# A change to a kernel

A Trainium2 kernel in Tile for eight cores. Each change is traced through the code before it is run; then its result is given, and at the end why.

## The inputs

From the reference program:

~~~python
D_MODEL = 1024
BATCH = 1
SEQ = 1024
DEPTH = 1
GRID_W = 64
CTX_LEN = 256
N_MIXERS = 2
M_HEADS = 4
M_DV = D_MODEL // M_HEADS
M_DK = M_DV // 2
M_CHUNK = 128
M_PROJ = 2 * M_HEADS * M_DK + 2 * M_HEADS * M_DV + 4 * M_HEADS
F_GROUPS = 8
F_GROUP_DIM = D_MODEL // F_GROUPS
FFN_DIM = 2816
CONV_W = 3
EPS = 1e-6
kernel_name = "hybrid_mlstm_fourier_dit_block"
_drawn_inputs = setup_float32
def setup_float32(seed: int = 0) -> dict:
    key = jax.random.key(0)
    ks = jax.random.split(key, 24)
    D, F = D_MODEL, FFN_DIM
    NA = (DEPTH + N_MIXERS - 1) // N_MIXERS
    NB = DEPTH // N_MIXERS
    nrm = jax.random.normal
    x = nrm(ks[0], (BATCH, SEQ, D), jnp.float32)
    c = nrm(ks[1], (BATCH, D), jnp.float32)
    ctx = nrm(ks[2], (BATCH, CTX_LEN, D), jnp.float32)
    c_ctx = nrm(ks[3], (D,), jnp.float32)
    ada_w = nrm(ks[4], (DEPTH, D, 6 * D), jnp.float32) * D ** -0.5
    ada_b = 0.02 * nrm(ks[5], (DEPTH, 6 * D), jnp.float32)
    pre_mix_g = 1.0 + 0.05 * nrm(ks[6], (DEPTH, D), jnp.float32)
    post_mix_g = 1.0 + 0.05 * nrm(ks[7], (DEPTH, D), jnp.float32)
    pre_ffn_g = 1.0 + 0.05 * nrm(ks[8], (DEPTH, D), jnp.float32)
    post_ffn_g = 1.0 + 0.05 * nrm(ks[9], (DEPTH, D), jnp.float32)
    ffn_up_w = nrm(ks[10], (DEPTH, D, 2 * F), jnp.float32) * D ** -0.5
    ffn_conv_w = nrm(ks[11], (DEPTH, CONV_W, F), jnp.float32) * CONV_W ** -0.5
    ffn_conv_b = 0.02 * nrm(ks[12], (DEPTH, F), jnp.float32)
    ffn_down_w = nrm(ks[13], (DEPTH, F, D), jnp.float32) * F ** -0.5
    m_in_w = nrm(ks[14], (NA, D, M_PROJ), jnp.float32) * D ** -0.5
    lin_b = 0.02 * nrm(ks[15], (NA, M_PROJ - 4 * M_HEADS), jnp.float32)
    f_base = jnp.linspace(3.0, 6.0, M_HEADS, dtype=jnp.float32)
    gn = 0.1 * nrm(ks[16], (NA, 4, M_HEADS), jnp.float32)
    gate_b = gn + jnp.stack([jnp.zeros_like(f_base), f_base, jnp.zeros_like(f_base), f_base])[None]
    m_in_b = jnp.concatenate([lin_b, gate_b.reshape(NA, 4 * M_HEADS)], axis=-1)
    m_norm_g = 1.0 + 0.05 * nrm(ks[17], (NA, M_HEADS * M_DV), jnp.float32)
    m_out_w = nrm(ks[18], (NA, M_HEADS * M_DV, D), jnp.float32) * (M_HEADS * M_DV) ** -0.5
    f_out_w = nrm(ks[19], (NB, D, D), jnp.float32) * D ** -0.5
    f_out_b = 0.02 * nrm(ks[20], (NB, D), jnp.float32)
    return {"x": x, "c": c, "ctx": ctx, "c_ctx": c_ctx,
            "ada_w": ada_w, "ada_b": ada_b,
            "pre_mix_g": pre_mix_g, "post_mix_g": post_mix_g,
            "pre_ffn_g": pre_ffn_g, "post_ffn_g": post_ffn_g,
            "ffn_up_w": ffn_up_w, "ffn_conv_w": ffn_conv_w, "ffn_conv_b": ffn_conv_b,
            "ffn_down_w": ffn_down_w,
            "m_in_w": m_in_w, "m_in_b": m_in_b, "m_norm_g": m_norm_g, "m_out_w": m_out_w,
            "f_out_w": f_out_w, "f_out_b": f_out_b}
def setup_float32(seed=0):
    import zlib
    import numpy as np
    out = dict(_drawn_inputs(seed))
    spreads = {}
    factors = {'ffn_conv_b': 7.751}
    for name, (base, spread) in spreads.items():
        noise = np.random.default_rng([zlib.crc32(name.encode()), seed]).standard_normal(out[name].shape)
        drawn = base * np.exp(spread * noise) if base else spread * noise
        out[name] = __import__('jax').numpy.asarray(drawn.astype(out[name].dtype))
    for name, factor in factors.items():
        out[name] = (out[name] * factor).astype(out[name].dtype)
    return out
def setup_inputs():
    return {k: jnp.asarray(v).astype(jnp.bfloat16) for k, v in setup_float32(0).items()}
~~~

## The kernel

This version passes the check below.

~~~python
import concourse.bass as bass
from concourse import libnrt, mybir
AX = ("core_a", "core_b", "hbm")
BF = mybir.dt.bfloat16
F32 = mybir.dt.float32
ACT = mybir.ActivationFunctionType
ALU = mybir.AluOpType
AXX = mybir.AxisListType.X
EPS = 1e-6
NEG = -1e30
def input_shard_spec():
    return {
        "c": (None, AX),
        "c_ctx": (AX,),
        "ada_w": (None, AX, None),
    }
def kernel(tc, ins, outs):
    nc = tc.nc
    out = outs[0]
    class Ordered:
        def __init__(self, engine):
            self.engine = engine
        def __getattr__(self, name):
            call = getattr(self.engine, name)
            def run(*args, **kw):
                done = call(*args, **kw)
                if hasattr(done, "ins"):
                    tc.keep_in_program_order(done)
                return done
            return run
    V, S, G, T, Y = (Ordered(e) for e in (nc.vector, nc.scalar, nc.gpsimd, nc.tensor, nc.sync))
    ds = bass.ds
    x, ctx = ins["x"], ins["ctx"]
    w_in, b_in = ins["m_in_w"], ins["m_in_b"]
    with tc.sbuf_pool(name="sb", bufs=1) as sb, tc.sbuf_pool(name="wk", bufs=4) as wk, tc.psum_pool(
        name="ps", bufs=6
    ) as psp, tc.psum_pool(name="pacc", bufs=1) as pacc:
        def ps(shape, dtype=F32):
            return psp.tile(shape, dtype, name="ps", tag="ps")
        def st(shape, dtype, name, tag=None):
            return sb.tile(shape, dtype, name=name, tag=tag or name)
        sync_dep = mybir.DependencyInfo(mybir.DependencyClass.Sync, mybir.DependencyReason.DATA)
        def after(ins_, first):
            tc.add_manual_dep(ins_.ins, first.ins.name, sync_dep, reason="hold")
            return ins_
        c2 = st([128, 2], BF, "c2")
        S.dma_start(out=c2[:, 0:1], in_=ins["c"][0].unsqueeze(1))
        S.dma_start(out=c2[:, 1:2], in_=ins["c_ctx"][:].unsqueeze(1))
        adaw = st([128, 6144], BF, "adaw")
        Y.dma_start(out=adaw[:, 0:2048], in_=ins["ada_w"][0, :, 0:2048])
        def rows(ap):
            return ap.rearrange("(a b) -> a b", b=128)
        vr = st([56, 128], BF, "vr")
        S.dma_start(out=vr[0:48, :], in_=rows(ins["ada_b"][0]))
        S.dma_start(out=vr[48:56, :], in_=rows(ins["pre_mix_g"][0]))
        S.preload_act_table_set("natural_log_exp_and_others")
        idf = st([128, 128], F32, "idf")
        G.memset(idf[:], 1.0)
        G.affine_select(out=idf[:], in_=idf[:], compare_op=ALU.is_equal, fill=0.0, base=0, pattern=[[-1, 128]], channel_multiplier=1)
        idb = st([128, 128], BF, "idb")
        G.tensor_copy(idb[:], idf[:])
        nidb = st([128, 128], BF, "nidb")
        onesf = st([128, 128], F32, "onesf")
        V.memset(onesf[:], 1.0)
        onesb = st([1, 128], BF, "onesb")
        V.memset(onesb[:], 1.0)
        mhalf = st([128, 6], F32, "mhalf")
        G.memset(mhalf[:], -0.5)
        stk = st([128, 3, 128], F32, "stk")
        V.memset(stk[:], 1.0)
        for a in range(3):
            sgn = 1 if a != 1 else -1
            G.affine_select(out=stk[:, a, :], in_=stk[:, a, :], compare_op=ALU.is_ge, fill=0.0, base=0, pattern=[[sgn, 128]], channel_multiplier=-sgn)
        G.tensor_scalar_mul(nidb[:], idf[:], -1.0)
        pid = nc.partition_id()
        hd = pid // 2
        par = pid % 2
        partner = hd * 2 + par * (-1) + 1
        xx = [st([128, 2, 2, 1024], BF, f"xx{n}", tag=f"w{n}") for n in range(3)]
        xt = [xx[i // 2][:, 0, i % 2] for i in range(6)]
        xs = [xx[i // 2][:, 1, i % 2] for i in range(6)]
        for i in range(4):
            Y.dma_start(
                out=xt[2 + i], in_=x[0, ds(128 * i + par * (512 + 128 * (3 - 2 * i)), 128), :]
            )
        for i in range(2):
            Y.dma_start(out=xt[i], in_=ctx[0, ds(128 * i + par * (128 * (1 - 2 * i)), 128), :])
        vr1 = st([28, 128], BF, "vr1")
        vr2 = st([88, 128], BF, "vr2")
        w3 = w_in[0].rearrange("(k p) n -> p k n", p=128)
        gw16 = st([128, 8, 16], BF, "gw16")
        wkk = st([128, 8, 128], BF, "wkk")
        wq = st([128, 8, 128], BF, "wq")
        wv = st([128, 8, 260], BF, "wv")
        wo = st([128, 8, 256], BF, "wo")
        Y.dma_start(out=gw16[:], in_=w3[:, :, 3072:3088])
        for h in range(2):
            Y.dma_start(out=wv[:, 4 * h : 4 * h + 4, 0:256], in_=w3[:, 4 * h : 4 * h + 4, ds(hd * 256 + 1024, 256)])
        brow = st([1, 516], BF, "brow")
        b16 = st([1, 16], BF, "b16")
        Y.dma_start(out=b16[:], in_=b_in[0:1, 3072:3088])
        Y.dma_start(out=brow[:, 0:256], in_=b_in[0:1, ds(hd * 256 + 1024, 256)])
        Y.dma_start(out=brow[:, 260:516], in_=b_in[0:1, ds(hd * 256 + 2048, 256)])
        Y.dma_start(out=vr1[26:27, :], in_=b_in[0:1, ds(hd * 128, 128)])
        Y.dma_start(out=vr1[27:28, :], in_=b_in[0:1, ds(hd * 128 + 512, 128)])
        for row, name in [(0, "pre_ffn_g"), (8, "post_mix_g"), (16, "post_ffn_g")]:
            Y.dma_start(out=vr1[row : row + 8, :], in_=rows(ins[name][0]))
        Y.dma_start(out=vr1[24:26, :], in_=rows(ins["m_norm_g"][0, ds(hd * 256, 256)]))
        tri = st([128, 2, 128], F32, "tri")
        msk = st([128, 2, 128], BF, "msk")
        G.tensor_copy(tri[:], stk[:, ds(par, 2), :])
        G.tensor_scalar(out=msk[:], in0=tri[:], scalar1=-1.0, scalar2=-NEG, op0=ALU.add, op1=ALU.mult)
        vv = st([128, 6, 257], BF, "vv")
        V.memset(vv[:, :, 256:257], 1.0)
        ex = st([128, 12], F32, "ex")
        V.memset(ex[:], 0.0)
        rm = st([128, 12], F32, "rm")
        V.memset(rm[:, 0:1], 0.0)
        V.memset(rm[:, 7:8], NEG)
        sq = st([128, 4, 3], F32, "sq")
        V.memset(sq[:], 0.0)
        def rsq(o, i, scale):
            G.tensor_scalar(out=o, in0=i, scalar1=scale, scalar2=EPS, op0=ALU.mult, op1=ALU.add)
            G.tensor_tensor(o, o, mhalf[:, 0 : o.shape[1]], op=ALU.pow)
        epsc = st([128, 1], F32, "epsc")
        V.memset(epsc[:], EPS)
        def rsa(o, i, scale):
            S.activation(o, i, ACT.Ln, scale=scale, bias=epsc[:])
            return S.activation(o, o, ACT.Exp, scale=-0.5)
        wout = [st([128, 4, 1024], BF, f"wout{i}", tag=f"w{9 + i}") for i in range(2)]
        xr = st([128, 1024], BF, "xr")
        u3 = ins["ffn_up_w"][0].rearrange("(k p) n -> p k n", p=128)
        d3 = ins["ffn_down_w"][0].rearrange("(f p) n -> p f n", p=128)
        pieces = [("u", q) for q in range(6)] + [("d", 0)]
        for g in (3, 4):
            pieces += [("u", 2 * g), ("u", 2 * g + 1), ("d", g - 2)]
        pieces += [("u", 10), ("d", 3), ("d", 4), ("d", 5)]
        slots = [f"w{i}" for i in (0, 1, 2, 3, 4, 5, 6, 7, 8, 9, 10, 0, 1, 2, 3, 4, 5)]
        fw = {}
        def load(n, gate=None):
            kind, q = pieces[n]
            t = st([128, 4096], BF, f"fw{n}", tag=slots[n])
            if kind == "u":
                v = t[:].rearrange("p (a k n) -> p a k n", a=2, k=8)
                d = [Y.dma_start(out=v[:, a], in_=u3[:, :, a * 2816 + q * 256 : a * 2816 + q * 256 + 256]) for a in range(2)]
            else:
                v = t[:].rearrange("p (f n) -> p f n", n=1024)
                d = [
                    Y.dma_start(out=v[:, 2 * h : 2 * h + 2], in_=d3[:, 4 * q + 2 * h : 4 * q + 2 * h + 2, :])
                    for h in range(2 if q < 5 else 1)
                ]
            if gate is not None:
                for i in d:
                    after(i, gate)
            fw[(kind, q)] = v
        adas = st([128, 96], F32, "adas")
        adr1 = st([128, 8, 32], F32, "adr1")
        adr2 = st([128, 8, 64], F32, "adr2")
        mx = st([128, 2], F32, "mx")
        mall = st([128, 8, 2], F32, "mall")
        stx = st([128, 258], BF, "stx")
        stall = st([128, 8, 258], BF, "stall")
        yT = st([128, 2, 512], BF, "yT")
        yall = st([128, 2, 8, 64], BF, "yall")
        V.memset(stx[:, 257:258], 0.0)
        fin = [st([128, 512], BF, f"fin{h}") for h in range(2)]
        fa = [st([128, 8, 512], BF, f"fa{h}") for h in range(2)]
        with tc.collective(
            replica_groups=[list(range(8))],
            shared_outs=[adr1[:], adr2[:], mall[:], stall[:], yall[:], fa[0][:], fa[1][:]],
            sems=7,
        ) as cc:
            sems = list(cc.sems)
            def bcast(o, i, **kw):
                s = sems.pop(0)
                inc = cc.remote_dma_broadcast_einops(o, i, remote_sem=s, **kw)
                tc.keep_in_program_order(cc.last_trigger)
                cc.wait_inc(s, inc, acquire=[o])
            ce = st([128, 2], F32, "ce")
            S.activation(ce[:], c2[:], ACT.Exp, scale=-1.0)
            V.tensor_scalar_add(ce[:], ce[:], 1.0)
            V.reciprocal(ce[:], ce[:])
            csil = st([128, 2], BF, "csil")
            V.tensor_tensor(csil[:], c2[:], ce[:], op=ALU.mult)
            pv = pacc.tile([128, 56], BF, name="pv", tag="acc0")
            T.transpose(pv[:], vr[:], idb[0:56, 0:56])
            vt = st([128, 84], F32, "vt")
            S.copy(vt[:, 0:56], pv[:])
            pa = ps([128, 32])
            for ct in range(16):
                T.matmul(pa[:, 2 * ct : 2 * ct + 2], lhsT=adaw[:, ct * 128 : (ct + 1) * 128], rhs=csil[:], start=True, stop=True)
            b16v = b16[:].rearrange("p (g h) -> p g h", h=4)
            G.tensor_copy(brow[:, 256:258].unsqueeze(2), b16v[:, ds(par * 2, 2), ds(hd, 1)])
            G.tensor_copy(brow[:, 258:260].unsqueeze(2), b16v[:, ds(par * (-2) + 2, 2), ds(hd, 1)])
            ad1 = V.tensor_copy(adas[:, 0:32], pa[:, 0:32])
            bcast(adr1[:], adas[:, 0:32], repeat="R p f -> S p R f")
            def held(**kw):
                after(Y.dma_start(**kw), ad1)
            held(out=wq[:], in_=w3[:, :, ds(hd * 128, 128)])
            held(out=wkk[:], in_=w3[:, :, ds(hd * 128 + 512, 128)])
            held(out=wo[:], in_=w3[:, :, ds(hd * 256 + 2048, 256)])
            held(out=vr2[0:66, :], in_=ins["ffn_conv_w"][0].rearrange("j (a b) -> (j a) b", b=128))
            held(out=vr2[66:88, :], in_=rows(ins["ffn_conv_b"][0]))
            wo3 = ins["m_out_w"][0].rearrange("(k p) n -> p k n", p=128)
            for i in range(2):
                held(out=wout[i][:], in_=wo3[:, 4 * i : 4 * i + 4, :])
            held(out=adaw[:, 2048:6144], in_=ins["ada_w"][0, :, 2048:6144])
            held(out=xr[0:64, :], in_=x[0, ds(pid * 64, 64), :])
            held(out=xr[64:128, :], in_=x[0, ds(hd * (-128) + par * 64 + 896, 64), :])
            for n in range(3):
                load(n, ad1)
            bb = st([128, 260], F32, "bb")
            def warm(n, rhs):
                p = ps([128, 512])
                for _ in range(n):
                    T.matmul(p[:, 0 : rhs.shape[1]], lhsT=idb[:], rhs=rhs, start=True, stop=True)
            warm(24, nidb[:])
            ss = st([128, 6], F32, "ss")
            rs = st([128, 6], F32, "rs")
            junk = st([128, 1024], BF, "junk")
            junk2 = st([128, 1024], BF, "junk2")
            def square(i, act):
                if act:
                    S.activation(junk[:], xt[i], ACT.Square, accum_out=ss[:, i : i + 1])
                else:
                    V.scalar_tensor_tensor(junk2[:], in0=xt[i], scalar=1.0, in1=xt[i], op0=ALU.mult, op1=ALU.mult, accum_out=ss[:, i : i + 1])
            dg = st([128, 6, 128], BF, "dg")
            def diags(lo):
                for i in (lo, lo + 1):
                    V.tensor_scalar_mul(dg[:, i, :], idb[:], rs[:, i : i + 1])
            def turn(o, i, k):
                T.matmul(o, lhsT=xt[i][:, k * 128 : (k + 1) * 128], rhs=dg[:, i, :], start=True, stop=True)
            def affine(o, i, a, b, act):
                if act:
                    return S.activation(o, i, ACT.Identity, scale=a, bias=b)
                else:
                    return V.tensor_scalar(out=o, in0=i, scalar1=a, scalar2=b, op0=ALU.mult, op1=ALU.add)
            hxT = st([128, 8, 768], BF, "hxT")
            mod = st([128, 48, 2], F32, "mod")
            B1 = st([128, 8, 2], F32, "B1")
            ng = st([128, 2], F32, "ng")
            A1 = st([128, 8, 2], F32, "A1")
            square(2, True)
            square(3, False)
            square(4, True)
            rsa(rs[:, 2:4], ss[:, 2:4], 1.0 / 1024)
            square(5, False)
            rsa(rs[:, 4:6], ss[:, 4:6], 1.0 / 1024)
            diags(2)
            diags(4)
            kk = (0, 2, 1, 3, 4, 6, 5, 7)
            ptx = {k: ps([128, 512]) for k in kk[:6]}
            for k in kk[6:]:
                ptx[k] = pacc.tile([128, 512], F32, name="ptx", tag=f"acc{kk.index(k) % 2}")
            for i in range(4):
                for k in kk:
                    turn(ptx[k][:, i * 128 : (i + 1) * 128], 2 + i, k)
            V.tensor_reduce(out=mod[:, 0:16, :].rearrange("p a b -> p (a b)"), in_=adr1[:].rearrange("p r f -> p f r"), axis=AXX, op=ALU.add)
            for j in range(2):
                V.tensor_tensor(A1[:, :, j], mod[:, 8:16, j], vt[:, 8:16], op=ALU.add)
                V.scalar_tensor_tensor(A1[:, :, j], in0=A1[:, :, j], scalar=1.0, in1=vt[:, 48:56], op0=ALU.add, op1=ALU.mult)
                V.tensor_tensor(B1[:, :, j], mod[:, 0:8, j], vt[:, 0:8], op=ALU.add)
            for k in kk:
                affine(hxT[:, k, 256:768], ptx[k][:], A1[:, k, 0:1], B1[:, k, 0:1], k // 2 % 2)
            square(0, True)
            square(1, False)
            rsa(rs[:, 0:2], ss[:, 0:2], 1.0 / 1024)
            diags(0)
            gwv = gw16[:].rearrange("p k (g h) -> p k g h", h=4)
            G.tensor_copy(wv[:, :, 256:258].unsqueeze(3), gwv[:, :, ds(par * 2, 2), ds(hd, 1)])
            G.tensor_copy(wv[:, :, 258:260].unsqueeze(3), gwv[:, :, ds(par * (-2) + 2, 2), ds(hd, 1)])
            lz = st([128, 2, 10], F32, "lz")
            li, z = lz[:, 0], lz[:, 1]
            def vmm(p, i, k):
                T.matmul(p[:], lhsT=hxT[:, k, i * 128 : (i + 1) * 128], rhs=wv[:, k, :], start=(k == 0), stop=(k == 7))
            def vevac(p, i):
                V.tensor_tensor(lz[:, :, i], p[:, 256:258], bb[:, 256:258], op=ALU.add)
                if i >= 2:
                    V.tensor_tensor(lz[:, :, 11 - i], p[:, 258:260], bb[:, 258:260], op=ALU.add)
                V.tensor_tensor(vv[:, i, 0:256], p[:, 0:256], bb[:, 0:256], op=ALU.add)
            p0, p1 = ps([128, 260]), ps([128, 260])
            for k in kk:
                vmm(p0, 2, k)
                vmm(p1, 3, k)
            ptc = [pacc.tile([128, 2, 256], F32, name="ptc", tag=f"acc{i}") for i in range(2)] + [ps([128, 2, 256]) for i in range(2)]
            for i in range(2):
                for k in range(8):
                    turn(ptc[k // 2][:, k % 2, i * 128 : (i + 1) * 128], i, k)
            pb = ps([128, 260])
            T.matmul(pb[:], lhsT=onesb[:], rhs=brow[:, 0:260], start=True, stop=True)
            S.copy(bb[:], pb[:])
            pv1 = ps([128, 28], BF)
            T.transpose(pv1[:], vr1[:], idb[0:28, 0:28])
            for k in (0, 4, 1, 5, 2, 6, 3, 7):
                affine(hxT[:, k, 0:256], ptc[k // 2][:, k % 2, :], A1[:, k, 1:2], B1[:, k, 1:2], k // 4)
            vevac(p0, 2)
            vevac(p1, 3)
            V.tensor_copy(vt[:, 56:84], pv1[:])
            V.tensor_scalar_mul(ng[:], vt[:, 80:82], 0.5)
            for i in (4, 5, 0, 1):
                p0 = ps([128, 260])
                for k in range(8):
                    vmm(p0, i, k)
                vevac(p0, i)
            qT = st([128, 512], BF, "qT")
            kT = st([128, 768], BF, "kT")
            sg = st([128, 4, 256], F32, "sg")
            def oproj(j):
                p = ps([128, 256])
                T.matmul(p[:], lhsT=onesb[:], rhs=brow[:, 260:516], start=True, stop=False)
                for k in range(8):
                    T.matmul(p[:], lhsT=hxT[:, k, 256 + j * 128 : 384 + j * 128], rhs=wo[:, k, :], start=False, stop=(k == 7))
                return S.activation(sg[:, j, :], p[:], ACT.Tanh, scale=0.5)
            lf = st([128, 10], F32, "lf")
            V.scalar_tensor_tensor(lf[:], in0=z, scalar=-1.0, in1=z, op0=ALU.mult, op1=ALU.max)
            S.activation(lf[:], lf[:], ACT.Exp, scale=-1.0)
            ln = S.activation(lf[:], lf[:], ACT.Ln, bias=1.0)
            S.preload_act_table_set("exp_and_others")
            V.scalar_tensor_tensor(lf[:], in0=z, scalar=0.0, in1=lf[:], op0=ALU.min, op1=ALU.subtract)
            V.tensor_tensor_scan(ex[:, 1:7], onesf[:, 0:6], lf[:, 0:6], 0.0, ALU.mult, ALU.add)
            V.tensor_tensor_scan(ex[:, 8:12], onesf[:, 0:4], lf[:, 6:10], 0.0, ALU.mult, ALU.add)
            pq = ps([128, 512])
            for k in range(8):
                T.matmul(pq[:], lhsT=wq[:, k, :], rhs=hxT[:, k, 256:768], start=(k == 0), stop=(k == 7))
            V.tensor_scalar(out=qT[:], in0=pq[:], scalar1=vt[:, 82:83], scalar2=128.0 ** -0.5, op0=ALU.add, op1=ALU.mult)
            pg = ps([128, 11])
            T.matmul(pg[:, 0:6], lhsT=tri[:, 0, :], rhs=lf[:, 0:6], start=True, stop=False)
            T.matmul(pg[:, 0:6], lhsT=onesf[:], rhs=ex[:, 0:6], start=False, stop=True)
            T.matmul(pg[:, 6:10], lhsT=tri[:, 1, :], rhs=lf[:, 6:10], start=True, stop=False)
            T.matmul(pg[:, 6:10], lhsT=onesf[:], rhs=ex[:, 7:11], start=False, stop=True)
            T.matmul(pg[:, 10:11], lhsT=onesf[:], rhs=ex[:, 6:7], start=True, stop=True)
            Gs = st([128, 11], F32, "Gs")
            V.tensor_copy(Gs[:], pg[:])
            a10 = st([128, 10], F32, "a10")
            V.tensor_tensor(a10[:], li, Gs[:, 0:10], op=ALU.subtract)
            ab = st([128, 10], BF, "ab")
            V.tensor_copy(ab[:], a10[:])
            abf = st([128, 10], F32, "abf")
            V.tensor_copy(abf[:], ab[:])
            pk = ps([128, 512])
            for k in range(8):
                T.matmul(pk[:], lhsT=wkk[:, k, :], rhs=hxT[:, k, 256:768], start=(k == 0), stop=(k == 7))
            S.activation(kT[:, 256:768], pk[:], ACT.Identity, bias=vt[:, 83:84])
            pt = ps([10, 128])
            T.transpose(pt[:], abf[:], idf[:])
            tm = st([10, 1], F32, "tm")
            V.tensor_reduce(out=tm[:], in_=pt[:], axis=AXX, op=ALU.max)
            dm = st([128, 8], F32, "dm")
            def diag(d):
                pd = ps([128, 4, 128])
                for j in range(4):
                    col = 2 + j if d == 0 else 6 + j
                    T.matmul(pd[:, j, :], lhsT=ab[:, col : col + 1].to_broadcast([128, 128]), rhs=idb[:], start=True, stop=False)
                    T.matmul(pd[:, j, :], lhsT=idb[:], rhs=msk[:, 1 - d, :], start=False, stop=True)
                V.tensor_reduce(out=dm[:, 4 * d : 4 * d + 4], in_=pd[:], axis=AXX, op=ALU.max)
            diag(0)
            diag(1)
            pkc = ps([128, 256])
            for k in range(8):
                T.matmul(pkc[:], lhsT=wkk[:, k, :], rhs=hxT[:, k, 0:256], start=(k == 0), stop=(k == 7))
            S.activation(kT[:, 0:256], pkc[:], ACT.Identity, bias=vt[:, 83:84])
            pm = ps([128, 10])
            T.matmul(pm[:], lhsT=tm[:].to_broadcast([10, 128]), rhs=idf[0:10, 0:10], start=True, stop=True)
            oproj(3)
            oproj(2)
            tms = st([128, 10], F32, "tms")
            V.tensor_copy(tms[:], pm[:])
            V.tensor_tensor_scan(rm[:, 1:7], tms[:, 0:6], tms[:, 0:6], 0.0, ALU.max, ALU.max)
            V.tensor_tensor_scan(rm[:, 8:12], tms[:, 6:10], tms[:, 6:10], NEG, ALU.max, ALU.max)
            V.tensor_tensor(mx[:, 0:1], Gs[:, 10:11], rm[:, 6:7], op=ALU.add)
            V.tensor_copy(mx[:, 1:2], mx[:, 0:1])
            bcast(mall[:], mx[:], repeat="R p f -> S p R f")
            nMe = st([128, 1], F32, "nMe")
            V.tensor_scalar_mul(nMe[:], rm[:, 6:7], -1.0)
            ws = st([128, 6], F32, "ws")
            S.activation(ws[:], a10[:, 0:6], ACT.Exp, bias=nMe[:])
            M = st([128, 8], F32, "M")
            Mb = st([128, 8], BF, "Mb")
            V.tensor_tensor(M[:, 0:4], dm[:, 0:4], rm[:, 2:6], op=ALU.max)
            V.tensor_copy(Mb[:, 0:4], M[:, 0:4])
            V.tensor_tensor(M[:, 4:8], dm[:, 4:8], rm[:, 7:11], op=ALU.max)
            mv = st([128, 32], F32, "mv")
            A2 = st([128, 8], F32, "A2")
            pgc = st([128, 2, 8], BF, "pgc")
            pgb = st([128, 2, 1024], BF, "pgb")
            vt2 = st([128, 88], F32, "vt2")
            def ada_cols():
                V.tensor_reduce(out=mod[:, 16:48, :].rearrange("p a b -> p (a b)"), in_=adr2[:].rearrange("p r f -> p f r"), axis=AXX, op=ALU.add)
                V.tensor_tensor(mv[:], mod[:, 16:48, 0], vt[:, 16:48], op=ALU.add)
                V.scalar_tensor_tensor(A2[:], in0=mv[:, 16:24], scalar=1.0, in1=vt[:, 56:64], op0=ALU.add, op1=ALU.mult)
                V.tensor_tensor(pgc[:, 0, :], mv[:, 0:8], vt[:, 64:72], op=ALU.mult)
                V.tensor_tensor(pgc[:, 1, :], mv[:, 24:32], vt[:, 72:80], op=ALU.mult)
            def ada_rows(a):
                for hf in range(2):
                    p = ps([128, 4, 128])
                    for k in range(4):
                        kx = hf * 4 + k
                        T.matmul(p[:, k, :], lhsT=pgc[:, a, kx : kx + 1].to_broadcast([128, 128]), rhs=idb[:], start=True, stop=True)
                    S.copy(pgb[:, a, hf * 512 : (hf + 1) * 512], p[:].rearrange("p a b -> p (a b)"))
            Pn = [fa[0][:, i, :] for i in range(6)]
            Pf = [fa[1][:, i, :] for i in range(4)]
            def brow_mm(p, j, col, d, masked):
                T.matmul(p[:, j * 128 : (j + 1) * 128], lhsT=Mb[:, col : col + 1].to_broadcast([128, 128]), rhs=nidb[:], start=True, stop=not masked)
                if masked:
                    T.matmul(p[:, j * 128 : (j + 1) * 128], lhsT=idb[:], rhs=msk[:, d, :], start=False, stop=True)
            def score(i):
                pS = ps([128, 512])
                T.matmul(pS[:], lhsT=kT[:, i * 128 : (i + 1) * 128], rhs=qT[:], start=True, stop=True)
                return pS
            def near(i, pS, p):
                lo = max(0, i - 2) * 128
                E = wk.tile([128, 512], F32, name="E", tag="E")
                S.activation(E[:, lo:], p[:, lo:], ACT.Exp, bias=a10[:, i : i + 1])
                V.tensor_tensor(Pn[i][:, lo:], pS[:, lo:], E[:, lo:], op=ALU.mult)
            pbc = ps([128, 512])
            for j in range(4):
                brow_mm(pbc, j, j, 0, False)
            near(0, score(0), pbc)
            near(1, score(1), pbc)
            pkk = pacc.tile([128, 6, 128], BF, name="pkk", tag="acc0")
            for i in range(6):
                T.transpose(pkk[:, i, :], kT[:, i * 128 : (i + 1) * 128], idb[:])
            kw = st([128, 6, 128], BF, "kw")
            for i in range(6):
                V.tensor_scalar_mul(kw[:, i, :], pkk[:, i, :], ws[:, i : i + 1])
            def state():
                pc = pacc.tile([128, 257], F32, name="pc", tag="acc1")
                for i in range(6):
                    T.matmul(pc[:], lhsT=kw[:, i, :], rhs=vv[:, i, :], start=(i == 0), stop=(i == 5))
                sx = V.tensor_copy(stx[:, 0:257], pc[:])
                bcast(stall[:], stx[:], repeat="R p f -> S p R f")
                for n in range(3, 7):
                    load(n, sx)
            min_ = st([128, 2], F32, "min_")
            G.tensor_copy(min_[:], mall[:, ds(partner, 1), :].squeeze(1))
            G.tensor_scalar(out=Mb[:, 4:8], in0=M[:, 4:8], scalar1=min_[:, 0:1], scalar2=None, op0=ALU.max)
            mt = st([128, 8], F32, "mt")
            fl = st([128, 8], F32, "fl")
            for o in range(4):
                pS = score(2 + o)
                p = ps([128, 512])
                for j in range(o, 4):
                    brow_mm(p, j, j, 0, j == o)
                near(2 + o, pS, p)
                if o == 0:
                    state()
                p = ps([128, 512])
                for j in range(o + 1):
                    brow_mm(p, j, 7 - j, 1, j == o)
                hi = (o + 1) * 128
                E = wk.tile([128, 512], F32, name="E", tag="E")
                S.activation(E[:, :hi], p[:, :hi], ACT.Exp, bias=a10[:, 9 - o : 10 - o])
                V.tensor_tensor(Pf[o][:, :hi], pS[:, :hi], E[:, :hi], op=ALU.mult)
                if o == 1:
                    V.tensor_tensor(mt[:], Gs[:, 2:10], Mb[:], op=ALU.add)
                    S.activation(fl[:], mt[:], ACT.Exp, scale=-1.0)
            p = ps([128, 512])
            for j in range(4):
                brow_mm(p, j, 7 - j, 1, False)
            E = wk.tile([128, 512], F32, name="E", tag="E")
            S.activation(E[:], p[:], ACT.Exp, bias=min_[:, 0:1])
            qb = st([128, 512], BF, "qb")
            V.tensor_tensor(qb[:], qT[:], E[:], op=ALU.mult)
            t1 = fa[1][:, 4:8, :].bitcast(F32)
            hs = st([128, 4, 256], F32, "hs", tag="wv")
            hg = st([128, 4, 256], BF, "hg", tag="wq")
            hj = st([128, 256], BF, "hj")
            hss = st([128, 4], F32, "hss")
            hr = st([128, 4], F32, "hr")
            rn = st([128, 8], F32, "rn")
            yb = st([128, 4, 256], BF, "yb")
            Cin = st([128, 258], BF, "Cin")
            pns = []
            def absmax(r, f):
                V.scalar_tensor_tensor(r, in0=r, scalar=-1.0, in1=r, op0=ALU.mult, op1=ALU.max)
                V.tensor_tensor(r, r, f, op=ALU.max)
                V.reciprocal(r, r)
            G.tensor_copy(Cin[:], stall[:, ds(partner, 1), :].squeeze(1))
            for j in range(4):
                p = ps([128, 257])
                for i in range(3 + j):
                    T.matmul(p[:], lhsT=Pn[i][:, j * 128 : (j + 1) * 128], rhs=vv[:, i, :], start=(i == 0), stop=(i == 2 + j))
                V.tensor_copy(rn[:, j : j + 1], p[:, 256:257])
                pns.append(p)
            absmax(rn[:, 0:4], fl[:, 0:4])
            for j in range(4):
                S.activation(t1[:, j, :], pns[j][:, 0:256], ACT.Copy, scale=rn[:, j : j + 1])
            pfs = [pacc.tile([128, 257], F32, name="pf", tag=f"acc{i}") for i in range(2)] + [ps([128, 257]) for _ in range(2)]
            js = (3, 2, 1, 0)
            for n, j in enumerate(js):
                p = pfs[n]
                for i in range(j, 4):
                    T.matmul(p[:], lhsT=Pf[i][:, j * 128 : (j + 1) * 128], rhs=vv[:, 2 + i, :], start=(i == j), stop=False)
            for n, j in enumerate(js):
                T.matmul(pfs[n][:], lhsT=qb[:, j * 128 : (j + 1) * 128], rhs=Cin[:, 0:257], start=False, stop=True)
            for n in range(4):
                V.tensor_copy(rn[:, 4 + n : 5 + n], pfs[n][:, 256:257])
            absmax(rn[:, 4:8], fl[:, 4:8])
            for b in range(2):
                for n in (2 * b, 2 * b + 1):
                    j = js[n]
                    V.scalar_tensor_tensor(hs[:, n, :], in0=pfs[n][:, 0:256], scalar=rn[:, 4 + n : 5 + n], in1=t1[:, j, :], op0=ALU.mult, op1=ALU.add)
                    S.activation(hj[:], hs[:, n, :], ACT.Square, accum_out=hss[:, n : n + 1])
                rsq(hr[:, 2 * b : 2 * b + 2], hss[:, 2 * b : 2 * b + 2], 1.0 / 256)
                if b == 0:
                    oproj(1)
                    oproj(0)
            for n, j in enumerate(js):
                V.scalar_tensor_tensor(hg[:, n, :], in0=sg[:, j, :], scalar=1.0, in1=hs[:, n, :], op0=ALU.add, op1=ALU.mult)
            pa2 = ps([128, 64])
            for ct in range(32):
                T.matmul(pa2[:, 2 * ct : 2 * ct + 2], lhsT=adaw[:, (16 + ct) * 128 : (17 + ct) * 128], rhs=csil[:], start=True, stop=True)
            S.copy(adas[:, 32:96], pa2[:])
            bcast(adr2[:], adas[:, 32:96], repeat="R p f -> S p R f")
            py = [ps([128, 512], BF) for _ in range(2)]
            for n, j in enumerate(js):
                if n % 2:
                    S.activation(yb[:, j, :], hg[:, n, :], ACT.Copy, scale=hr[:, n : n + 1])
                else:
                    V.tensor_scalar_mul(yb[:, j, :], hg[:, n, :], hr[:, n : n + 1])
                for ct in range(2):
                    T.transpose(py[ct][:, j * 128 : (j + 1) * 128], yb[:, j, ct * 128 : (ct + 1) * 128], idb[:])
            yi = V.tensor_scalar_mul(yT[:, 0, :], py[0][:], ng[:, 0:1])
            ya = S.activation(yT[:, 1, :], py[1][:], ACT.Copy, scale=ng[:, 1:2])
            bcast(yall[:], yT[:], rearrange="R p c (S t) -> S p c R t")
            S.activation(junk[:], xr[:], ACT.Square, accum_out=sq[:, 3, 0:1])
            S.preload_act_table_set("natural_log_exp_and_others")
            for n in range(7, 9):
                load(n, yi)
            warm(8, yT[:, 0, :])
            ada_cols()
            ada_rows(0)
            u = st([128, 1024], F32, "u", tag="hxT")
            x1 = st([128, 1024], F32, "x1", tag="sg")
            cuts = (slice(0, 512), slice(512, 896), slice(896, 1024))
            for c, sl in enumerate(cuts):
                w = sl.stop - sl.start
                p = ps([128, w])
                n = 0
                for hh in range(4):
                    for ct in range(2):
                        T.matmul(p[:], lhsT=yall[:, ct, 2 * hh : 2 * hh + 2, :].rearrange("p r t -> p (r t)"), rhs=wout[hh // 2][:, (2 * hh + ct) % 4, sl], start=(n == 0), stop=(n == 7))
                        n += 1
                S.activation(junk[:, sl], p[:], ACT.Square, accum_out=sq[:, 0, c : c + 1])
                V.tensor_tensor(u[:, sl], p[:], pgb[:, 0, sl], op=ALU.mult)
                V.scalar_tensor_tensor(junk2[:, sl], in0=u[:, sl], scalar=2.0, in1=xr[:, sl], op0=ALU.mult, op1=ALU.mult, accum_out=sq[:, 2, c : c + 1])
                if c == 0:
                    S.activation(junk[:, sl], u[:, sl], ACT.Square, accum_out=sq[:, 1, c : c + 1])
            S.activation(junk[:, cuts[1]], u[:, cuts[1]], ACT.Square, accum_out=sq[:, 1, 1:2])
            V.scalar_tensor_tensor(junk2[:, cuts[2]], in0=u[:, cuts[2]], scalar=1.0, in1=u[:, cuts[2]], op0=ALU.mult, op1=ALU.mult, accum_out=sq[:, 1, 2:3])
            for n in range(9, 17):
                load(n)
            warm(6, yT[:, 1, :])
            pg2 = []
            for hf in range(2):
                p = ps([128, 4, 128])
                for k in range(4):
                    kx = hf * 4 + k
                    T.matmul(p[:, k, :], lhsT=pgc[:, 1, kx : kx + 1].to_broadcast([128, 128]), rhs=idb[:], start=True, stop=True)
                pg2.append(p)
            pvt = ps([128, 88], BF)
            T.transpose(pvt[:], vr2[:], idb[0:88, 0:88])
            warm(8, yT[:, 1, :])
            sm = st([128, 4], F32, "sm")
            V.tensor_reduce(out=sm[:], in_=sq[:], axis=AXX, op=ALU.add)
            r1 = st([128, 1], F32, "r1")
            rsa(r1[:], sm[:, 0:1], 1.0 / 1024)
            r2 = st([128, 1], F32, "r2")
            G.tensor_scalar(out=r2[:], in0=sm[:, 1:2], scalar1=r1[:], scalar2=sm[:, 2:3], op0=ALU.mult, op1=ALU.add)
            G.tensor_scalar(out=r2[:], in0=r2[:], scalar1=r1[:], scalar2=sm[:, 3:4], op0=ALU.mult, op1=ALU.add)
            G.tensor_scalar_max(r2[:], r2[:], 0.0)
            rsa(r2[:], r2[:], 1.0 / 1024)
            for hf in range(2):
                sl = slice(hf * 512, (hf + 1) * 512)
                V.scalar_tensor_tensor(x1[:, sl], in0=u[:, sl], scalar=r1[:], in1=xr[:, sl], op0=ALU.mult, op1=ALU.add)
            xn = st([128, 1024], BF, "xn", tag="junk2")
            hx2T = st([128, 8, 128], BF, "hx2T")
            for hf in range(2):
                sl = slice(hf * 512, (hf + 1) * 512)
                ph = ps([128, 4, 128], BF)
                if hf == 0:
                    V.tensor_scalar_mul(xn[:, sl], x1[:, sl], r2[:])
                else:
                    S.activation(xn[:, sl], x1[:, sl], ACT.Copy, scale=r2[:])
                for k in range(4):
                    T.transpose(ph[:, k, :], xn[:, (4 * hf + k) * 128 : (4 * hf + k + 1) * 128], idb[:])
                for k in range(4):
                    kx = 4 * hf + k
                    af = affine(hx2T[:, kx, :], ph[:, k, :], A2[:, kx : kx + 1], mv[:, 8 + kx : 9 + kx], hf)
            S.preload_act_table_set("silu_and_others")
            for hf in range(2):
                S.copy(pgb[:, 1, hf * 512 : (hf + 1) * 512], pg2[hf][:].rearrange("p a b -> p (a b)"))
            S.copy(vt2[:], pvt[:])
            actT = st([128, 22, 128], BF, "actT")
            acc = [pacc.tile([128, 512], F32, name="acc", tag=f"acc{i}") for i in range(2)]
            def up(g):
                nf_ = 4 if g < 5 else 2
                pg_ = ps([128, 4, 2, 64])
                pu = ps([128, 4, 128])
                for f in range(nf_):
                    w = fw[("u", (4 * g + f) // 2)]
                    fs = slice((f % 2) * 128, (f % 2) * 128 + 128)
                    for a, o in ((1, pg_[:, f].rearrange("p r t -> p (r t)")), (0, pu[:, f])):
                        for k in range(8):
                            T.matmul(o, lhsT=w[:, a, k, fs], rhs=hx2T[:, k, :], start=(k == 0), stop=(k == 7))
                tg = wk.tile([128, 4, 2, 64], F32, name="tg", tag="E")
                for f in range(nf_):
                    ft = 4 * g + f
                    S.activation(tg[:, f], pg_[:, f], ACT.Identity, scale=vt2[:, 22 + ft : 23 + ft], bias=vt2[:, 66 + ft : 67 + ft])
                for f in range(nf_):
                    ft = 4 * g + f
                    V.scalar_tensor_tensor(tg[:, f, :, 1:64], in0=pg_[:, f, :, 0:63], scalar=vt2[:, ft : ft + 1], in1=tg[:, f, :, 1:64], op0=ALU.mult, op1=ALU.add)
                    V.scalar_tensor_tensor(tg[:, f, :, 0:63], in0=pg_[:, f, :, 1:64], scalar=vt2[:, 44 + ft : 45 + ft], in1=tg[:, f, :, 0:63], op0=ALU.mult, op1=ALU.add)
                sv = wk.tile([128, 4, 128], F32, name="sv", tag="E")
                S.activation(sv[:, 0:nf_], tg[:, 0:nf_].rearrange("p f r t -> p f (r t)"), ACT.Silu)
                V.tensor_tensor(actT[:, 4 * g : 4 * g + nf_, :], sv[:, 0:nf_], pu[:, 0:nf_], op=ALU.mult)
            def down(g):
                for f in range(4 if g < 5 else 2):
                    ft = 4 * g + f
                    for hf in range(2):
                        T.matmul(acc[hf][:], lhsT=actT[:, ft, :], rhs=fw[("d", g)][:, f, hf * 512 : (hf + 1) * 512], start=(ft == 0), stop=(ft == 21))
            up(0)
            up(1)
            for g in range(2, 6):
                up(g)
                down(g - 2)
            down(4)
            down(5)
            sq3 = st([128, 2], F32, "sq3")
            r3 = st([128, 1], F32, "r3")
            u2 = st([128, 1024], F32, "u2", tag="hxT")
            for hf in range(2):
                sl = slice(hf * 512, (hf + 1) * 512)
                S.activation(junk[:, sl], acc[hf][:], ACT.Square, accum_out=sq3[:, hf : hf + 1])
                V.tensor_tensor(u2[:, sl], acc[hf][:], pgb[:, 1, sl], op=ALU.mult)
            V.tensor_tensor(r3[:], sq3[:, 0:1], sq3[:, 1:2], op=ALU.add)
            rsq(r3[:], r3[:], 1.0 / 1024)
            for hf in range(2):
                sl = slice(hf * 512, (hf + 1) * 512)
                V.scalar_tensor_tensor(fin[hf][:], in0=u2[:, sl], scalar=r3[:], in1=x1[:, sl], op0=ALU.mult, op1=ALU.add)
            phys = libnrt.logical_to_physical_core_id
            mask = libnrt.get_dma_mask_from_physical
            for arm in tc.SwitchCoreId([mybir.EngineType.Pool, mybir.EngineType.SP], n=128):
                rank = arm.logical % 8
                base = arm.logical - rank
                dst = phys(base)
                to = libnrt.PhysicalAddress.from_phys(dst)
                for hf in range(2):
                    cc.remote_dma(
                        fa[hf][:, rank, :],
                        fin[hf][:],
                        remote_sem=sems[hf],
                        pid=to.pnc,
                        routing_id=to.rid,
                        dma_engine_mask=mask(arm.pa.phys, dst),
                    )
                if rank == 0:
                    total = sum(bin(mask(phys(base + r), dst)).count("1") for r in range(8))
                    for hf in range(2):
                        sl = slice(hf * 512, (hf + 1) * 512)
                        cc.wait_inc(sems[hf], total, acquire=[fa[hf][:]])
                        nc.sync.dma_start(out=out[0, 0:512, sl].rearrange("(r t) n -> t r n", t=64), in_=fa[hf][0:64])
                        for i in range(4):
                            lo = 896 - 128 * i
                            nc.sync.dma_start(out=out[0, lo : lo + 128, sl].rearrange("(r t) n -> t r n", t=64), in_=fa[hf][64:128, 2 * i : 2 * i + 2, :])
~~~

## The check

Each version is built for the chip and then run in the instruction-level simulator with its race detector on. The run must end, and the outputs must be finite and agree with the reference within bounds. A version can fail by a data race, a semaphore race, a deadlock, NaN or inf, wrong values, a read of memory that it has not written, or a refusal by the build. The simulator fills memory that was never written with NaN and refuses most reads of bytes that still belong to an earlier tile. Tile gives a tile its slot at its first write; tiles of one tag take their slots in the order in which the code first writes them, while other ready work may be reordered; a deadlock over slots is found when the kernel is built.

## Change 1, to the kernel above

~~~diff
--- before.py
+++ after.py
@@ -190,8 +190,6 @@
             for ct in range(16):
                 T.matmul(pa[:, 2 * ct : 2 * ct + 2], lhsT=adaw[:, ct * 128 : (ct + 1) * 128], rhs=csil[:], start=True, stop=True)
             b16v = b16[:].rearrange("p (g h) -> p g h", h=4)
-            G.tensor_copy(brow[:, 256:258].unsqueeze(2), b16v[:, ds(par * 2, 2), ds(hd, 1)])
-            G.tensor_copy(brow[:, 258:260].unsqueeze(2), b16v[:, ds(par * (-2) + 2, 2), ds(hd, 1)])
             ad1 = V.tensor_copy(adas[:, 0:32], pa[:, 0:32])
             bcast(adr1[:], adas[:, 0:32], repeat="R p f -> S p R f")
             def held(**kw):
@@ -242,30 +240,33 @@
             A1 = st([128, 8, 2], F32, "A1")
             square(2, True)
             square(3, False)
+            rsa(rs[:, 2:4], ss[:, 2:4], 1.0 / 1024)
             square(4, True)
-            rsa(rs[:, 2:4], ss[:, 2:4], 1.0 / 1024)
+            V.tensor_reduce(out=mod[:, 0:16, :].rearrange("p a b -> p (a b)"), in_=adr1[:].rearrange("p r f -> p f r"), axis=AXX, op=ALU.add)
             square(5, False)
             rsa(rs[:, 4:6], ss[:, 4:6], 1.0 / 1024)
             diags(2)
-            diags(4)
-            kk = (0, 2, 1, 3, 4, 6, 5, 7)
+            kk = (0, 1, 2, 5, 3, 6, 4, 7)
             ptx = {k: ps([128, 512]) for k in kk[:6]}
             for k in kk[6:]:
                 ptx[k] = pacc.tile([128, 512], F32, name="ptx", tag=f"acc{kk.index(k) % 2}")
             for i in range(4):
                 for k in kk:
                     turn(ptx[k][:, i * 128 : (i + 1) * 128], 2 + i, k)
-            V.tensor_reduce(out=mod[:, 0:16, :].rearrange("p a b -> p (a b)"), in_=adr1[:].rearrange("p r f -> p f r"), axis=AXX, op=ALU.add)
             for j in range(2):
                 V.tensor_tensor(A1[:, :, j], mod[:, 8:16, j], vt[:, 8:16], op=ALU.add)
                 V.scalar_tensor_tensor(A1[:, :, j], in0=A1[:, :, j], scalar=1.0, in1=vt[:, 48:56], op0=ALU.add, op1=ALU.mult)
                 V.tensor_tensor(B1[:, :, j], mod[:, 0:8, j], vt[:, 0:8], op=ALU.add)
+            diags(4)
+            square(0, True)
+            square(1, True)
+            rsa(rs[:, 0:2], ss[:, 0:2], 1.0 / 1024)
             for k in kk:
-                affine(hxT[:, k, 256:768], ptx[k][:], A1[:, k, 0:1], B1[:, k, 0:1], k // 2 % 2)
-            square(0, True)
-            square(1, False)
-            rsa(rs[:, 0:2], ss[:, 0:2], 1.0 / 1024)
-            diags(0)
+                affine(hxT[:, k, 256:768], ptx[k][:], A1[:, k, 0:1], B1[:, k, 0:1], k > 4)
+                if k == 3:
+                    diags(0)
+            G.tensor_copy(brow[:, 256:258].unsqueeze(2), b16v[:, ds(par * 2, 2), ds(hd, 1)])
+            G.tensor_copy(brow[:, 258:260].unsqueeze(2), b16v[:, ds(par * (-2) + 2, 2), ds(hd, 1)])
             gwv = gw16[:].rearrange("p k (g h) -> p k g h", h=4)
             G.tensor_copy(wv[:, :, 256:258].unsqueeze(3), gwv[:, :, ds(par * 2, 2), ds(hd, 1)])
             G.tensor_copy(wv[:, :, 258:260].unsqueeze(3), gwv[:, :, ds(par * (-2) + 2, 2), ds(hd, 1)])
@@ -283,25 +284,26 @@
                 vmm(p0, 2, k)
                 vmm(p1, 3, k)
             ptc = [pacc.tile([128, 2, 256], F32, name="ptc", tag=f"acc{i}") for i in range(2)] + [ps([128, 2, 256]) for i in range(2)]
-            for i in range(2):
-                for k in range(8):
+            for k in range(8):
+                for i in range(2):
                     turn(ptc[k // 2][:, k % 2, i * 128 : (i + 1) * 128], i, k)
             pb = ps([128, 260])
             T.matmul(pb[:], lhsT=onesb[:], rhs=brow[:, 0:260], start=True, stop=True)
             S.copy(bb[:], pb[:])
-            pv1 = ps([128, 28], BF)
-            T.transpose(pv1[:], vr1[:], idb[0:28, 0:28])
-            for k in (0, 4, 1, 5, 2, 6, 3, 7):
-                affine(hxT[:, k, 0:256], ptc[k // 2][:, k % 2, :], A1[:, k, 1:2], B1[:, k, 1:2], k // 4)
-            vevac(p0, 2)
-            vevac(p1, 3)
-            V.tensor_copy(vt[:, 56:84], pv1[:])
-            V.tensor_scalar_mul(ng[:], vt[:, 80:82], 0.5)
+            for n, k in enumerate((0, 2, 1, 3, 4, 6, 5, 7)):
+                affine(hxT[:, k, 0:256], ptc[k // 2][:, k % 2, :], A1[:, k, 1:2], B1[:, k, 1:2], k // 2 % 2)
+                if n == 3:
+                    vevac(p0, 2)
+                    vevac(p1, 3)
             for i in (4, 5, 0, 1):
                 p0 = ps([128, 260])
                 for k in range(8):
                     vmm(p0, i, k)
                 vevac(p0, i)
+            pv1 = ps([128, 28], BF)
+            T.transpose(pv1[:], vr1[:], idb[0:28, 0:28])
+            V.tensor_copy(vt[:, 56:84], pv1[:])
+            V.tensor_scalar_mul(ng[:], vt[:, 80:82], 0.5)
             qT = st([128, 512], BF, "qT")
             kT = st([128, 768], BF, "kT")
             sg = st([128, 4, 256], F32, "sg")
~~~

### Trace

1. The hunks, in diff order.
 - Hunk 1 removes two `G.tensor_copy(brow[:, 256:258]...)` / `brow[:, 258:260]` gate-bias copies from before the first broadcast.
 - Hunk 2a moves `rsa(rs[:, 2:4], ...)` before `square(4, True)`, and the `tensor_reduce` of `adr1` into `mod` before `square(5, False)`.
 - Hunk 2b removes `diags(4)` after `diags(2)` and adds it after the A1/B1 loop. It touches `dg[:, 4:6, :]`.
 - Hunk 2c alters `kk` to (0,1,2,5,3,6,4,7), which changes which `ptx` tiles sit in `ps` and in `acc0`/`acc1`.
 - Hunk 2d moves `square(0)`, `square(1)` (now both ScalarE) and their `rsa` before the affines. The engine split becomes `k > 4`, and `diags(0)` is placed after k == 3.
 - Hunk 2e re-adds the two `brow` copies after the affines.
 - Hunk 3 swaps the `turn` loop nest for `ptc`, reorders the ctx affines, places `vevac(p0, 2)` and `vevac(p1, 3)` after n == 3, and moves `pv1`, `vt[:, 56:84]` and `ng` below the V projection.

2. The `brow` copies. Do columns 256:260 still have a writer before their first reader? The only reader of that range is `T.matmul(pb[:], lhsT=onesb[:], rhs=brow[:, 0:260], ...)`, in hunk 3. Both copies now stand before it in program order, and `b16v` is still defined earlier. The DMAs fill 0:256 and 260:516, so the four columns are complete when `pb` reads them. Both operands are in SBUF, which GpSimd may access. Closed.

3. The `rsa` and `adr1` moves.
 - `rsa(rs[:, 2:4], ss[:, 2:4])` needs `ss` columns 2 and 3, from `square(2, True)` and `square(3, False)`. Both precede it.
 - The reduce reads `adr1`, acquired by the earlier `bcast`. On VectorE it now stands before `square(5, False)`, so VectorE stalls there for the remote cores.
 - Could that stall close a cycle? The send needs `adas[:, 0:32]`, written by `ad1`, an earlier VectorE instruction. Nothing before the send needs `square(5)`. The stall ends once all eight cores have sent.
 - `mod[:, 0:16]` is written before A1/B1 read it. Closed.

4. `diags(4)`. Who writes `dg[:, 4, :]` and `dg[:, 5, :]` before the turns read them?
 - The writer is `V.tensor_scalar_mul(dg[:, i, :], idb[:], rs[:, i : i + 1])` with `i in (lo, lo + 1)`. `diags(2)` writes indices 2 and 3 only.
 - The reader is `T.matmul(o, lhsT=xt[i][...], rhs=dg[:, i, :], start=True, stop=True)`, called as `turn(ptx[k][:, i * 128 : (i + 1) * 128], 2 + i, k)`.
 - First trip, i = 0: reads `dg[:, 2]`, written. i = 1: reads `dg[:, 3]`, written.
 - i = 2, k = 0: reads `dg[:, 4]`. The only earlier `dg` write is `diags(2)`, which covers elements 256 to 511 of each partition; this trip reads 512 to 639.
 - Last trip, i = 3, k = 7: reads `dg[:, 5]`, elements 640 to 767, also unwritten.
 - Thus 16 of the 32 turns read unwritten bytes.

5. Could scheduling place `diags(4)` ahead of those turns? Tile derives dependencies from the order in which accesses are traced. The turns come first, so the later `diags(4)` is a write after a read and waits for them. The `Ordered` wrapper also keeps each engine in program order. There is no earlier iteration and no other tile with tag `dg`, whose pool has `bufs=1`, so no previous contents serve. `diags(0)` writes indices 0 and 1 and does not help. The read of never-written memory holds on every schedule and every core.

6. Where does the value go? The simulator's fill for such bytes is NaN, so the rhs is NaN. Columns 256:512 of every `ptx[k]` become NaN, and the affines put them into `hxT[:, k, 512:768]`, which feeds q, k, v and the gates. Nothing masks them on that path. The read of unwritten bytes is the first event; the NaN is its consequence.

7. Slots for the new `kk`, checked for an earlier build deadlock.
 - `ps` order: `pa`, the warm tile, six `ptx` (k = 0,1,2,5,3,6), `p0`, `p1`, two `ptc`, `pb`, then four V tiles and `pv1`. `ptx[4]` takes `acc0` and `ptx[7]` takes `acc1`.
 - `pa` is released by the `ad1` copy and the warm tile by its last matmul, so six slots are available to `ptx`.
 - VectorE affines are k = 0,1,2,3, then `diags(0)`, then 4; ScalarE has 5,6,7. `diags(0)` needs `rs[:, 0:2]`, produced by ScalarE before its affines. None of these waits on a later tile, so all eight `ptx` drain.
 - `p0`, `p1`, two `ptc`, `pb` and V tile i = 4 fill six slots. The tile for i = 5 needs one back: `vevac(p0, 2)` needs `bb`, from `S.copy(bb[:], pb[:])`, which stands before the ctx affines on ScalarE. `pb` is issued on TensorE before those V tiles. No cycle.

8. The ctx turns. Does the swapped nest damage PSUM? Each turn is a single matmul with start and stop on its own 128 columns. By the Trainium skill's PSUM page, a `first_mm` clears bits over the bank and not data, and no group here accumulates across turns, so order within the bank is immaterial. All 16 outputs are written before the affines. Closed.

9. The later `pv1`. `vt[:, 56:84]` is first read by `ng` (80:82), then `qT` (82:83), `kT` (83:84) and `ada_cols` (56:80). All follow the copy, and A1 uses 48:56 from `pv`. `junk` reuse by two ScalarE squares is only a discarded output. Closed.

10. Weighing. The moves in steps 2, 3, 7, 8 and 9 close. Step 4 does not: from i = 2 on, the turns use diagonals that nothing has written, on every schedule. A slot deadlock would come earlier, at build, but the order in step 7 drains. A data race is not expected, since the later write waits for the reads. The forecast is failure by a read of never-written memory, with NaN the symptom that follows and the nearest alternative label.

Verdict before the run: it reads memory that it has not written, or goes out of bounds (chance of passing: 2 in 100).

### Result

The version read memory that it had not written, or went out of bounds.

~~~text
concourse.bass_interp.WorkerFailure: Worker process crashed during simulation: 1 (exit code 1), 2 (exit code 1), 3 (exit code 1), 4 (exit code 1), 5 (exit code 1), 6 (exit code 1), 7 (exit code 1), 8 (exit code 1)
Worker 1 raised RuntimeError: Attempt to read data for sbuf tensor dg_284 (id: 62) accessed memory that's uninitialized
(The other workers' errors are in this exception's `raised`, and on stderr.)
~~~

## Trying a fix

Step 4 found this fault: worker 1's `dg_284` (id 62) is the tile `dg`, whose slices 4 and 5 the turns read before `diags(4)`. A repair must put those 16 turns behind that write. Splitting the loop does so and keeps the `diags(4)` line where the change put it.

~~~diff
--- before.py
+++ after.py
@@ -251,5 +251,5 @@
             for k in kk[6:]:
                 ptx[k] = pacc.tile([128, 512], F32, name="ptx", tag=f"acc{kk.index(k) % 2}")
-            for i in range(4):
+            for i in range(2):
                 for k in kk:
                     turn(ptx[k][:, i * 128 : (i + 1) * 128], 2 + i, k)
@@ -259,4 +259,7 @@
                 V.tensor_tensor(B1[:, :, j], mod[:, 0:8, j], vt[:, 0:8], op=ALU.add)
             diags(4)
+            for i in range(2, 4):
+                for k in kk:
+                    turn(ptx[k][:, i * 128 : (i + 1) * 128], 2 + i, k)
             square(0, True)
             square(1, True)
~~~

Every turn now follows the write of its diagonal, and all 32 still precede the affines. The first loop still opens all eight `ptx` tiles in the same order, so slot demand is unchanged. The turns write disjoint columns without accumulation. The A1/B1 work between the loops needs no TensorE result. The remaining risk is a second fault in the moved gate copies or context projections, which the early stop could have hidden; none shows in the code. Chance of passing: 92 in 100.

The patched version passed the check.

The pass confirms that all 32 turns now have their diagonals written first; the patched version was not run on a chip. The patch cures the fault and keeps the change, but the last 16 turns now wait behind A1/B1. Moving `diags(4)` above the loop would avoid that wait. All 32 turns still wait behind the `adr1` reduce, because the change put it ahead of `diags(2)` on VectorE. The statement in the try that the A1/B1 work "needs no TensorE result" is false: A1/B1 read `vt`, copied from the transpose `pv`, and sums of `pa`; they need no turn's result.

## Why change 1 failed

By the stated check, a read of never-written bytes can end the run, and here it did. Dependencies follow the order in which the code traces accesses, so a write traced later waits behind the reads instead of feeding them. Before the change `diags(2)` and `diags(4)` both stood ahead of the loop. A chip would be harmed too: by the code, half of the x columns in `ptx` would be products with whatever those bytes held.

The trace in hindsight. The forecast was right, and by the right cause. Step 4 decided it, and step 5 closed the one escape, a reordering of `diags(4)` ahead of the reads. The message confirms the buffer and the kind of fault; it does not give the index, which is likely 4.

Step 6's NaN downstream was not run, since the read was refused first. The patched version keeps the moves of steps 2, 3, 8 and 9 and passes, so the check found no fault in them together; none was run alone. It also builds with the tile order of step 7, so that order holds no slot deadlock.

To carry over. When a producer call such as `diags(4)` is moved below a loop, list the indices that each remaining earlier call writes and compare them with the indices that the loop reads over all its trips.
